# Causal masking of the mLSTM decay matrix moved from PSUM matmul accumulation to a GpSimd select after the exponential

A Trainium2 kernel in Tile, reviewed for correctness before it was run.

## The reference

~~~python
import jax
import jax.numpy as jnp
from jax import lax
import numpy as np
D_MODEL = 1024
BATCH = 1
SEQ = 256
DEPTH = 2
N_MIXERS = 2
EPS = 1e-6
A_HEADS = 16
A_GROUPS = 4
A_HEAD_DIM = 64
A_WIDTH = A_HEADS * A_HEAD_DIM
CMP_LEN = 32
CMP_STRIDE = 16
CMP_HIDDEN = 256
SLC_LEN = 64
SLC_TOP = 16
WIN = 512
Q_BLOCK = 64
A_KV_COLS = 6 * A_GROUPS * A_HEAD_DIM
A_SPLITS = (A_WIDTH, A_WIDTH + A_KV_COLS, A_WIDTH + A_KV_COLS + 3 * A_HEADS)
A_IN_COLS = 2 * A_WIDTH + A_KV_COLS + 3 * A_HEADS
B_HEADS = 8
B_QK_DIM = 128
B_V_DIM = 256
B_WIDTH = B_HEADS * B_V_DIM
B_QK_COLS = 2 * B_HEADS * B_QK_DIM
CONV_WIDTH = 4
CHUNK = 64
B_SPLITS = (B_QK_COLS, B_QK_COLS + B_WIDTH, B_QK_COLS + B_WIDTH + B_HEADS,
            B_QK_COLS + B_WIDTH + 2 * B_HEADS, B_QK_COLS + 2 * B_WIDTH + 2 * B_HEADS)
B_IN_COLS = B_QK_COLS + 3 * B_WIDTH + 2 * B_HEADS
kernel_name = 'nsa_mlstm_hybrid_block'
def rmsnorm(x, g):
    xf = x.astype(jnp.float32)
    xf = xf * lax.rsqrt(jnp.mean(xf * xf, axis=-1, keepdims=True) + EPS)
    return xf.astype(x.dtype) * g
def alibi_slopes(n):
    return jnp.asarray(2.0 ** (-8.0 * np.arange(1, n + 1) / n), jnp.float32)
def masked_probs(s, mask):
    s = jnp.where(mask, s, -jnp.inf)
    m = jnp.max(s, axis=-1, keepdims=True)
    m = jnp.where(jnp.isfinite(m), m, 0.0)
    p = jnp.exp(s - m)
    return p / jnp.maximum(jnp.sum(p, axis=-1, keepdims=True), 1e-30)
def selection_overlap(seq):
    n_cmp = seq // CMP_STRIDE - CMP_LEN // CMP_STRIDE + 1
    n_sel = seq // SLC_LEN
    c0 = np.arange(n_cmp)[:, None] * CMP_STRIDE
    s0 = np.arange(n_sel)[None, :] * SLC_LEN
    ov = np.clip(np.minimum(c0 + CMP_LEN, s0 + SLC_LEN) - np.maximum(c0, s0), 0, None)
    return jnp.asarray(ov / CMP_LEN, jnp.float32)
def compress_tokens(kv, pe, w1, b1, w2, b2):
    B, S, G, DH = kv.shape
    r = CMP_LEN // CMP_STRIDE
    n_chunk = S // CMP_STRIDE
    n_cmp = n_chunk - r + 1
    chunks = kv.reshape(B, n_chunk, CMP_STRIDE, G, DH)
    blocks = jnp.concatenate([chunks[:, i:i + n_cmp] for i in range(r)], axis=2) + pe[:, None, :]
    flat = blocks.transpose(0, 1, 3, 2, 4).reshape(B, n_cmp, G, CMP_LEN * DH)
    return jax.nn.gelu(flat @ w1 + b1) @ w2 + b2
def nsa_mixer(h, w_in, cmp_pe, cmp_w1, cmp_b1, cmp_w2, cmp_b2, w_out):
    B, S, _ = h.shape
    G, HG, DH = A_GROUPS, A_HEADS // A_GROUPS, A_HEAD_DIM
    f32 = jnp.float32
    scale = DH ** -0.5
    slopes = alibi_slopes(A_HEADS).reshape(G, HG)
    q, kv, gate_logits, z = jnp.split(h @ w_in, A_SPLITS, axis=-1)
    q = q.reshape(B, S, G, HG, DH)
    kv = kv.reshape(B, S, 6, G, DH)
    t = jnp.arange(S)
    k_cmp = compress_tokens(kv[:, :, 0], cmp_pe[0], cmp_w1[0], cmp_b1[0], cmp_w2[0], cmp_b2[0])
    v_cmp = compress_tokens(kv[:, :, 1], cmp_pe[1], cmp_w1[1], cmp_b1[1], cmp_w2[1], cmp_b2[1])
    n_cmp = k_cmp.shape[1]
    end_c = jnp.arange(n_cmp) * CMP_STRIDE + (CMP_LEN - 1)
    dist_c = (t[:, None] - end_c[None, :]).astype(f32)
    s_cmp = jnp.einsum('bsghd,bcgd->bghsc', q, k_cmp).astype(f32) * scale - slopes[:, :, None, None] * dist_c
    p_cmp = masked_probs(s_cmp, dist_c >= 0)
    o_cmp = jnp.einsum('bghsc,bcgd->bsghd', p_cmp.astype(v_cmp.dtype), v_cmp)
    n_sel = S // SLC_LEN
    n_top = min(SLC_TOP, n_sel)
    imp = jnp.einsum('bghsc,cj->bgsj', p_cmp, selection_overlap(S))
    blk = jnp.arange(n_sel)[None, :]
    cur = (t // SLC_LEN)[:, None]
    forced = (blk == 0) | (blk == cur) | (blk == cur - 1)
    score = jnp.where(forced, jnp.inf, jnp.where(blk <= cur, imp, -jnp.inf))
    _, sel_idx = lax.top_k(score, n_top)
    k_slc = kv[:, :, 2].reshape(B, n_sel, SLC_LEN, G, DH).transpose(0, 3, 1, 2, 4)
    v_slc = kv[:, :, 3].reshape(B, n_sel, SLC_LEN, G, DH).transpose(0, 3, 1, 2, 4)
    gather = jax.vmap(jax.vmap(lambda blocks, ix: blocks[ix]))
    pad = ((0, 0), (WIN, 0), (0, 0), (0, 0))
    k_win = jnp.pad(kv[:, :, 4], pad)
    v_win = jnp.pad(kv[:, :, 5], pad)
    n_qb = S // Q_BLOCK
    q_blocks = jnp.moveaxis(q.reshape(B, n_qb, Q_BLOCK, G, HG, DH), 1, 0)
    idx_blocks = jnp.moveaxis(sel_idx.reshape(B, G, n_qb, Q_BLOCK, n_top), 2, 0)
    def query_block(args):
        j, qb, ib = args
        q0 = j * Q_BLOCK
        tq = q0 + jnp.arange(Q_BLOCK)
        ks = gather(k_slc, ib)
        vs = gather(v_slc, ib)
        key_pos = ib[..., None] * SLC_LEN + jnp.arange(SLC_LEN)
        dist = (tq[None, None, :, None, None] - key_pos).astype(f32)[:, :, None]
        s = jnp.einsum('bqghd,bgqnkd->bghqnk', qb, ks).astype(f32) * scale - slopes[None, :, :, None, None, None] * dist
        p = masked_probs(s.reshape(B, G, HG, Q_BLOCK, -1), (dist >= 0).reshape(B, G, 1, Q_BLOCK, -1))
        o_s = jnp.einsum('bghqm,bgqmd->bqghd', p.astype(vs.dtype), vs.reshape(B, G, Q_BLOCK, -1, DH))
        kw = lax.dynamic_slice_in_dim(k_win, q0, WIN + Q_BLOCK, axis=1)
        vw = lax.dynamic_slice_in_dim(v_win, q0, WIN + Q_BLOCK, axis=1)
        kpos = q0 - WIN + jnp.arange(WIN + Q_BLOCK)
        dist_w = tq[:, None] - kpos[None, :]
        mask_w = (dist_w >= 0) & (dist_w < WIN) & (kpos[None, :] >= 0)
        s = jnp.einsum('bqghd,bkgd->bghqk', qb, kw).astype(f32) * scale - slopes[None, :, :, None, None] * dist_w.astype(f32)
        p = masked_probs(s, mask_w)
        o_w = jnp.einsum('bghqk,bkgd->bqghd', p.astype(vw.dtype), vw)
        return o_s, o_w
    o_slc, o_win = lax.map(query_block, (jnp.arange(n_qb), q_blocks, idx_blocks))
    o_slc = jnp.moveaxis(o_slc, 0, 1).reshape(B, S, G, HG, DH)
    o_win = jnp.moveaxis(o_win, 0, 1).reshape(B, S, G, HG, DH)
    gates = jax.nn.sigmoid(gate_logits).reshape(B, S, 3, G, HG, 1)
    o = gates[:, :, 0] * o_cmp + gates[:, :, 1] * o_slc + gates[:, :, 2] * o_win
    y = o.reshape(B, S, A_WIDTH) * jax.nn.silu(z)
    return y @ w_out
def causal_conv(x, w, b):
    C = x.shape[-1]
    y = lax.conv_general_dilated(x, w[:, None, :], window_strides=(1,), padding=[(CONV_WIDTH - 1, 0)],
                                 dimension_numbers=('NWC', 'WIO', 'NWC'), feature_group_count=C)
    return y + b
def mlstm_chunkwise(q, k, v, i_pre, log_f):
    B, H, S, DK = q.shape
    DV = v.shape[-1]
    N, L = S // CHUNK, CHUNK
    f32 = jnp.float32
    q = q.reshape(B, H, N, L, DK)
    k = k.reshape(B, H, N, L, DK)
    v = v.reshape(B, H, N, L, DV)
    i_pre = i_pre.reshape(B, H, N, L)
    b = jnp.cumsum(log_f.reshape(B, H, N, L), axis=-1)
    g = b[..., -1]
    a = g[..., None] - b + i_pre
    m_loc = jnp.max(a, axis=-1)
    w = jnp.exp(a - m_loc[..., None])
    c_loc = jnp.einsum('bhnlk,bhnlv->bhnkv', k * w[..., None], v)
    n_loc = jnp.einsum('bhnl,bhnlk->bhnk', w, k)
    def step(carry, xs):
        c_st, n_st, m_st = carry
        c_l, n_l, m_l, g_l = xs
        m_new = jnp.maximum(g_l + m_st, m_l)
        s_old = jnp.exp(g_l + m_st - m_new)
        s_new = jnp.exp(m_l - m_new)
        c_next = s_old[..., None, None] * c_st + s_new[..., None, None] * c_l
        n_next = s_old[..., None] * n_st + s_new[..., None] * n_l
        return (c_next, n_next, m_new), (c_st, n_st, m_st)
    init = (jnp.zeros((B, H, DK, DV), f32), jnp.zeros((B, H, DK), f32), jnp.zeros((B, H), f32))
    xs = (jnp.moveaxis(c_loc, 2, 0), jnp.moveaxis(n_loc, 2, 0), jnp.moveaxis(m_loc, 2, 0), jnp.moveaxis(g, 2, 0))
    _, (c_prev, n_prev, m_prev) = lax.scan(step, init, xs)
    c_prev = jnp.moveaxis(c_prev, 0, 2)
    n_prev = jnp.moveaxis(n_prev, 0, 2)
    m_prev = jnp.moveaxis(m_prev, 0, 2)
    causal = jnp.tril(jnp.ones((L, L), bool))
    log_d = jnp.where(causal, b[..., :, None] - b[..., None, :] + i_pre[..., None, :], -jnp.inf)
    m_inter = b + m_prev[..., None]
    m_j = jnp.maximum(jnp.max(log_d, axis=-1), m_inter)
    s = jnp.einsum('bhnjk,bhnsk->bhnjs', q, k) * jnp.exp(log_d - m_j[..., None])
    w_inter = jnp.exp(m_inter - m_j)
    num = jnp.einsum('bhnjs,bhnsv->bhnjv', s, v) + w_inter[..., None] * jnp.einsum('bhnjk,bhnkv->bhnjv', q, c_prev)
    den = jnp.sum(s, axis=-1) + w_inter * jnp.einsum('bhnjk,bhnk->bhnj', q, n_prev)
    h = num / jnp.maximum(jnp.abs(den), jnp.exp(-m_j))[..., None]
    return h.reshape(B, H, S, DV)
def mlstm_mixer(h, w_in, conv_w, conv_b, gate_b, head_g, w_out):
    B, S, _ = h.shape
    H, DK, DV = B_HEADS, B_QK_DIM, B_V_DIM
    f32 = jnp.float32
    qk, v, gi, gf, og, z = jnp.split(h @ w_in, B_SPLITS, axis=-1)
    qk = jax.nn.silu(causal_conv(qk, conv_w, conv_b))
    q, k = jnp.split(qk, 2, axis=-1)
    q = q.reshape(B, S, H, DK).transpose(0, 2, 1, 3).astype(f32)
    k = k.reshape(B, S, H, DK).transpose(0, 2, 1, 3).astype(f32) * (DK ** -0.5)
    v = v.reshape(B, S, H, DV).transpose(0, 2, 1, 3).astype(f32)
    i_pre = (gi + gate_b[0]).astype(f32).transpose(0, 2, 1)
    log_f = jax.nn.log_sigmoid((gf + gate_b[1]).astype(f32)).transpose(0, 2, 1)
    hh = mlstm_chunkwise(q, k, v, i_pre, log_f)
    hh = hh * lax.rsqrt(jnp.mean(hh * hh, axis=-1, keepdims=True) + EPS)
    hh = hh.transpose(0, 2, 1, 3).reshape(B, S, B_WIDTH).astype(h.dtype) * head_g
    y = jax.nn.sigmoid(og) * hh * jax.nn.silu(z)
    return y @ w_out
def setup_inputs(seed: int = 0) -> dict:
    key = jax.random.key(seed)
    ks = jax.random.split(key, 20)
    D = D_MODEL
    n_a = (DEPTH + 1) // 2
    n_b = DEPTH // 2
    def nrm(k, shape, s):
        return jax.random.normal(k, shape, jnp.float32) * s
    x = nrm(ks[0], (BATCH, SEQ, D), 1.0)
    c = nrm(ks[1], (BATCH, D), 1.0)
    ada_w = nrm(ks[2], (DEPTH, D, 3 * D), 0.3 * D ** -0.5)
    ada_b = nrm(ks[3], (DEPTH, 3 * D), 0.01)
    norm_g = 1.0 + nrm(ks[4], (DEPTH, D), 0.02)
    final_g = 1.0 + nrm(ks[5], (D,), 0.02)
    a_w_in = nrm(ks[6], (n_a, D, A_IN_COLS), D ** -0.5)
    a_cmp_pe = nrm(ks[7], (n_a, 2, CMP_LEN, A_HEAD_DIM), 0.1)
    a_cmp_w1 = nrm(ks[8], (n_a, 2, CMP_LEN * A_HEAD_DIM, CMP_HIDDEN), (CMP_LEN * A_HEAD_DIM) ** -0.5)
    a_cmp_b1 = nrm(ks[9], (n_a, 2, CMP_HIDDEN), 0.01)
    a_cmp_w2 = nrm(ks[10], (n_a, 2, CMP_HIDDEN, A_HEAD_DIM), CMP_HIDDEN ** -0.5)
    a_cmp_b2 = nrm(ks[11], (n_a, 2, A_HEAD_DIM), 0.01)
    a_w_out = nrm(ks[12], (n_a, A_WIDTH, D), A_WIDTH ** -0.5)
    b_w_in = nrm(ks[13], (n_b, D, B_IN_COLS), D ** -0.5)
    b_conv_w = nrm(ks[14], (n_b, CONV_WIDTH, B_QK_COLS), CONV_WIDTH ** -0.5)
    b_conv_b = nrm(ks[15], (n_b, B_QK_COLS), 0.01)
    b_i_bias = nrm(ks[16], (n_b, B_HEADS), 0.1)
    b_f_bias = jnp.linspace(3.0, 6.0, B_HEADS, dtype=jnp.float32)[None, :] + nrm(ks[17], (n_b, B_HEADS), 0.1)
    b_gate_b = jnp.stack([b_i_bias, b_f_bias], axis=1)
    b_head_g = 1.0 + nrm(ks[18], (n_b, B_WIDTH), 0.02)
    b_w_out = nrm(ks[19], (n_b, B_WIDTH, D), B_WIDTH ** -0.5)
    return {'x': x, 'c': c, 'ada_w': ada_w, 'ada_b': ada_b, 'norm_g': norm_g, 'final_g': final_g,
            'a_w_in': a_w_in, 'a_cmp_pe': a_cmp_pe, 'a_cmp_w1': a_cmp_w1, 'a_cmp_b1': a_cmp_b1,
            'a_cmp_w2': a_cmp_w2, 'a_cmp_b2': a_cmp_b2, 'a_w_out': a_w_out,
            'b_w_in': b_w_in, 'b_conv_w': b_conv_w, 'b_conv_b': b_conv_b, 'b_gate_b': b_gate_b,
            'b_head_g': b_head_g, 'b_w_out': b_w_out}
def reference(x, c, ada_w, ada_b, norm_g, final_g,
              a_w_in, a_cmp_pe, a_cmp_w1, a_cmp_b1, a_cmp_w2, a_cmp_b2, a_w_out,
              b_w_in, b_conv_w, b_conv_b, b_gate_b, b_head_g, b_w_out):
    for i in range(DEPTH):
        shift, scale, gate = jnp.split(c @ ada_w[i] + ada_b[i], 3, axis=-1)
        h = rmsnorm(x, norm_g[i]) * (1.0 + scale[:, None, :]) + shift[:, None, :]
        li = i // N_MIXERS
        if i % N_MIXERS == 0:
            y = nsa_mixer(h, a_w_in[li], a_cmp_pe[li], a_cmp_w1[li], a_cmp_b1[li],
                          a_cmp_w2[li], a_cmp_b2[li], a_w_out[li])
        else:
            y = mlstm_mixer(h, b_w_in[li], b_conv_w[li], b_conv_b[li], b_gate_b[li],
                            b_head_g[li], b_w_out[li])
        x = x + gate[:, None, :] * y
    return rmsnorm(x, final_g)
_drawn_inputs = setup_inputs
def setup_inputs(seed=0):
    import zlib
    import numpy as np
    out = dict(_drawn_inputs(seed))
    spreads = {}
    factors = {'ada_b': 8.0,
     'norm_g': 8.0,
     'final_g': 7.202,
     'a_cmp_pe': 7.765,
     'a_cmp_b1': 21.575,
     'a_cmp_b2': 42.338,
     'b_conv_b': 200.0,
     'b_head_g': 136.634}
    for name, (base, spread) in spreads.items():
        noise = np.random.default_rng([zlib.crc32(name.encode()), seed]).standard_normal(out[name].shape)
        drawn = base * np.exp(spread * noise) if base else spread * noise
        out[name] = jnp.asarray(drawn.astype(out[name].dtype))
    for name, factor in factors.items():
        out[name] = (out[name] * factor).astype(out[name].dtype)
    return out
~~~

## The kernel before

This version passed the check below.

Parts that the change does not touch are left out, as marked.

~~~python
import numpy as np
import concourse.bacc as bacc
import concourse.bass as bass
import concourse.tile as tile
from concourse import mybir
from concourse.bass_utils import run_bass_kernel_spmd
F32 = mybir.dt.float32
F32R = mybir.dt.float32r
BF16 = mybir.dt.bfloat16
I32 = mybir.dt.int32
AF = mybir.ActivationFunctionType
OP = mybir.AluOpType
AX = mybir.AxisListType
P = 128
SEQ = 256
D = 1024
KC = D // P
SLOPES = [float(np.float32(2.0 ** (-8.0 * h / 16))) for h in range(1, 17)]
BIG = 1e32
class Kernel:
    def __init__(self, nc, tc, t):
        self.nc, self.tc, self.t = nc, tc, t
        self.names = 0
    def nm(self, base):
        self.names += 1
        return f"{base}_{self.names}"
    def bank(self, i):
        return self.pp.tile([P, 512], F32, name=self.nm("bank"), tag=f"b{i}", bufs=1)
    def T(self, pool, shape, dt=F32, tag=None, bufs=1):
        tag = tag or self.nm("one")
        return pool.tile(shape, dt, name=self.nm(tag), tag=tag, bufs=bufs)
    RAW = 10
    WBUF = 6
    def stream_init(self):
        self.queue, self.loaded, self.pos, self.rpos = [], 0, 0, 0
        self.homes, self.guests, self.guests_in = {}, {}, False
        self.raws, self.parts, self.used, self.live = {}, {}, set(), []
        self.explicit, self.spare = False, {}
        self.mpos, self.pending = 0, []
    def add(self, kind, shape, src):
# ... lines 41 to 53 left out
    def _load_one(self):
# ... lines 55 to 61 left out
        else:
            raw = self.pw.tile([P, 1024], F32, name=self.nm("raw"), tag="raw", bufs=self.RAW)
# ... lines 64 to 71 left out
    def take_raw(self, count):
# ... lines 73 to 83 left out
        return out
    def take(self, hold=False):
        while self.queue[self.pos][0] is None:
            self.pos += 1
# ... lines 88 to 115 left out
    def part_tiles(self, m):
        if m in self.spare:
            return self.spare[m]
        return [self.pw.tile([P, 1024], F32R, name=self.nm(tag), tag=tag, bufs=self.WBUF) for tag in ("wh", "wl")]
# ... lines 120 to 166 left out
    def rms_rsqrt(self, ss, n, bias=None):
        nc, pc = self.nc, self.pc
        bias = self.eps if bias is None else bias
        S = lambda tag: self.T(pc, [P, 2], tag=tag, bufs=2)[:, :n]
# ... lines 171 to 190 left out
    def build(self):
        nc, tc = self.nc, self.tc
        with (
            tc.tile_pool(name="pc", bufs=1) as self.pc,
            tc.tile_pool(name="pw", bufs=1) as self.pw,
            tc.tile_pool(name="pp", bufs=1, space=bass.MemoryType.PSUM) as self.pp,
        ):
            with tc.tile_pool(name="p1", bufs=1) as self.p1:
                self.setup()
                self.layer1()
            with tc.tile_pool(name="p2", bufs=1) as self.p2:
                self.layer2()
    def warm(self, n, i=7):
        b = self.bank(i)
        for _ in range(n):
            self.nc.tensor.matmul(b, self.still[:, 0:P], self.still, start=True, stop=True)
    def setup(self):
        nc, t, pc = self.nc, self.t, self.pc
        tokens = self.T(pc, [P, 2, D + 32])
        self.x = tokens[:, :, 0:D]
        self.hh = self.T(pc, [P, KC, SEQ], F32R)
        self.hl = self.T(pc, [P, KC, SEQ], F32R)
        self.pca = self.T(pc, [P, 96])
        self.given = tokens[:, 0, D:]
        nc.sync.dma_start(tokens[:, 0], t["tokens"][0])
        nc.sync.dma_start(tokens[:, 1, 0:D], t["tokens"][1, :, 0:D])
        g = nc.gpsimd
        still = self.still = self.T(self.p1, [P, 512], BF16, tag="y32", bufs=2)
        nc.vector.memset(still, 0.0)
        self.warm(7)
        self.eps = self.T(pc, [P, 1])
        g.memset(self.eps, 1e-6)
        self.ones1 = self.T(self.p1, [P, 1])
        g.memset(self.ones1, 1.0)
        self.ident = self.T(pc, [P, P])
        g.memset(self.ident, 0.0)
        g.affine_select(self.ident, self.ident, pattern=[[-1, P]], compare_op=OP.not_equal, fill=1.0, base=0, channel_multiplier=1)
        self.sel = self.T(pc, [P, P])
        nc.vector.memset(self.sel, 0.0)
        for j in range(4):
            nc.vector.memset(self.sel[32 * j : 32 * j + 1], 1.0)
        early = self.T(self.p1, [P, 1216], tag="PcT")
        c = self.compress = early[:, 512:1216]
        self.b1bc, self.b2v = c[:, 0:256], c[:, 256:320]
        self.w2k = c[:, 320:576].rearrange("p (a j d) -> p a j d", a=2, j=2)
        self.w2v = c[:, 576:704].rearrange("p (a d) -> p a d", a=2)
        self.pcb = self.T(pc, [P, 96])
        self.bif = self.T(pc, [8, 2])
        self.int1 = self.T(pc, [P, 8], I32)
        self.intm = self.T(pc, [P, 8], I32)
        self.dm = self.T(self.p1, [P, 4, SEQ])
        g.iota(self.dm[:, 0], pattern=[[-1, SEQ]], base=P, channel_multiplier=1, allow_small_or_imprecise_dtypes=True)
        g.affine_select(self.dm[:, 0], self.dm[:, 0], pattern=[[-1, SEQ]], compare_op=OP.is_ge, fill=64 * BIG, base=P, channel_multiplier=1)
        self.dc = early[:, 0:512].rearrange("p (a i g s) -> p a i g s", a=2, i=4, g=4)
        slopes = tokens[:, 1, D : D + 16]
        for i in range(16):
            g.memset(slopes[:, i : i + 1], SLOPES[i % 4 * 4 + i // 4])
        for a in range(2):
            g.iota(self.dc[:, a].rearrange("p i g s -> p (i g) s"), pattern=[[0, 16], [-16, 16]], base=P * a - 31, channel_multiplier=1, allow_small_or_imprecise_dtypes=True)
            flat = self.dc[:, a].rearrange("p i g s -> p (i g) s")
            g.tensor_tensor(flat, flat, slopes.unsqueeze(2).to_broadcast([P, 16, 16]), op=OP.mult)
            g.affine_select(self.dc[:, a].rearrange("p i g s -> p (i g) s"), self.dc[:, a].rearrange("p i g s -> p (i g) s"), pattern=[[0, 16], [-16, 16]], compare_op=OP.is_ge, fill=BIG, base=P * a - 31, channel_multiplier=1)
        self.mask = self.T(pc, [P, P], BF16)
        self.identb = self.T(pc, [P, P], BF16)
        self.selh = self.T(pc, [P, 8], F32R)
        nc.vector.tensor_copy(self.selh, self.ident[:, 32:40])
        self.identr = self.T(self.p1, [P, P], F32R)
        nc.vector.tensor_copy(self.identr, self.ident)
        nc.vector.tensor_copy(self.selh[0:8], self.ident[0:8, 0:8])
    def late_constants(self):
        g = self.nc.gpsimd
        g.memset(self.int1, 1)
        g.memset(self.intm, 0x7FFFFFFF)
        m32 = self.T(self.p1, [P, P])
        g.memset(m32, 0.0)
        g.affine_select(m32, m32, pattern=[[1, P]], compare_op=OP.is_ge, fill=-1e30, base=0, channel_multiplier=-1)
        g.tensor_copy(self.mask, m32)
        g.tensor_copy(self.identb, self.ident)
    def small_loads(self):
        nc, t = self.nc, self.t
        self.first_small = [(self.pca[:, 32:89], t["second"])]
        self.small = [(self.bif, t["gate_b"]), (self.pcb, t["mixer"]), (self.compress, t["compress"])]
    def layer1(self):
        nc, t, pc, p1 = self.nc, self.t, self.pc, self.p1
        ident = self.ident
        self.stream_init()
        place = [[] for _ in range(KC)]
        def ada(kk):
            self.cols_stream(kk)
            if kk:
                tag, bufs = {3: ("KH", 1), 4: ("KL", 1), 7: ("KH", 1)}.get(kk, ("Q", 4))
                for n in range(2):
                    self.homes[len(self.queue) - 2 + n] = tag, n if bufs == 1 else 0, bufs
        def weights(kk, kind):
            c0, c1 = (0, 1024) if kind == "q" else (1024, 1792)
            place[kk].append(len(self.queue))
            self.add(kind, [P, c1 - c0], t["start"][kk, :, c0:c1])
        ada(0)
        for kk in range(KC - 1):
            weights(kk, "q")
            weights(kk, "s")
            ada(kk + 1)
        for kind in "sq":
            weights(KC - 1, kind)
        self.opening = place[0][0], place[1][0]
        def hidden(u):
            for j in range(2):
                self.add(None, [P, 4, 256], t["hidden"][2 * u + j])
        for kk in range(KC):
            self.add("s", [P, 816], t["keys"][kk])
        self.hidden_stream = hidden
        self.stream_rest()
        self.small_loads()
        with self.tc.manual_schedule(engines={mybir.EngineType.PE, mybir.EngineType.Activation, mybir.EngineType.DVE, mybir.EngineType.Pool, mybir.EngineType.SP}):
            self.first_phase(place)
            self.nsa(self.acc)
            self.boundary()
    def first_phase(self, place):
        nc, pc, p1, ident = self.nc, self.pc, self.p1, self.ident
        self.explicit = True
        pca = self.pca
        nc.vector.tensor_copy(pca[:, 0:32], self.given)
        self.crep = self.T(pc, [P, KC, 32])
        nc.vector.tensor_copy(self.crep, pca[:, 0:8].unsqueeze(2).to_broadcast([P, 8, 32]))
        nc.vector.scalar_tensor_tensor(pca[:, 24:32], pca[:, 24:32], 1.0, pca[:, 8:16], op0=OP.add, op1=OP.mult)
        self.cbc = self.T(p1, [P, D])
        wide = [self.bank(5 + 2 * h) for h in range(2)]
        for h in range(2):
            for k in range(4):
                nc.tensor.matmul(wide[h][:, k * P : k * P + P], pca[:, 4 * h + k : 4 * h + k + 1].to_broadcast([P, P]), ident, start=True, stop=True, skip_group_check=True)
        nc.vector.tensor_copy(self.cbc[:, 0:512], wide[0])
        self.warm(1, 6)
        xT = self.T(p1, [P, KC, SEQ], tag="xT")
        ss = self.T(p1, [P, 2], tag="ss2")
        nc.scalar.activation(ss[:, 0:1], self.eps, AF.Sqrt)
        xn = [self.T(p1, [P, D], tag=tag) for tag in ("KH", "KL")]
        for a in range(2):
# ... lines 328 to 358 left out
        def transposed(kc, n, b):
            b = b.rearrange("p (k m) -> p k m", k=n)
            for k in range(n):
                for a in range(2):
                    nc.tensor.transpose(b[:, k, a * P : a * P + P], xn[a][:, (kc + k) * P : (kc + k) * P + P], ident)
            return xT[:, kc : kc + n], b
        def parameters():
            nc.vector.scalar_tensor_tensor(pca[:, 80:88], pca[:, 80:88], 1.0, pca[:, 64:72], op0=OP.add, op1=OP.mult)
        def proj(kk):
            cols = ((8, 0), (6, 4)) if kk < KC - 1 else ((6, 4), (8, 0))
            parts = [self.take(hold=n > 0) for n in range(2)]
            for i, m in ((0, 0), (0, 1), (0, 2), (1, 0), (1, 2), (1, 1)) if kk < KC - 1 else ((0, 0), (0, 1), (0, 2), (1, 0), (1, 1), (1, 2)):
# ... lines 371 to 373 left out
                for ch in range(n):
                    out = acc[c0 + ch // 2][:, (ch % 2) * 256 : (ch % 2) * 256 + 256]
                    nc.tensor.matmul(out, w[:, ch * P : ch * P + P], h[:, kk], start=(kk == 0 and m == 0 and ch % 2 == 0), stop=(kk == 7 and m == 2), skip_group_check=True)
                    yield
        cols = self.T(pc, [P, 2], tag="cols", bufs=4)
# ... lines 379 to 381 left out
        for b in range(2):
            nc.tensor.matmul(ones[b][:, b : b + 1], A0[b], self.sel[:, 0:1], start=True, stop=True, skip_group_check=True)
        copies = [transposed(1, 2, self.bank(4))]
        for b in range(2):
# ... lines 386 to 438 left out
    def evac_cmp(self, acc, vector=False):
        nc, p1 = self.nc, self.p1
        E = self.T(p1, [P, 4, 17, 8], tag="tz", bufs=2)
# ... lines 442 to 451 left out
    def embed(self, n, o):
        F = self.F[n, o] = self.T(self.p1, [P, 8, 4, 16], tag="Pr", bufs=4)
        pe = self.pca[:, 32 + 16 * n + 8 * o : 40 + 16 * n + 8 * o]
        self.nc.vector.tensor_tensor(F.rearrange("p u g s -> p g s u"), self.E[n][:, :, o : 16 + o], pe.unsqueeze(1).unsqueeze(1).to_broadcast([P, 4, 16, 8]), op=OP.add)
    def dup_split(self, K, br, acc):
        nc = self.nc
        KH, KL = K
# ... lines 459 to 467 left out
    def gemm_tok(self, out, wh, wl, kk, a, first, last):
        nc = self.nc
        sl = slice(a * P, a * P + P)
        nc.tensor.matmul(out, self.hh[:, kk, sl], wh, start=first, stop=False, skip_group_check=True)
        nc.tensor.matmul(out, self.hh[:, kk, sl], wl, start=False, stop=False, skip_group_check=True)
        nc.tensor.matmul(out, self.hl[:, kk, sl], wh, start=False, stop=last, skip_group_check=True)
    def nsa(self, acc):
        nc, t, p1, pc, ident = self.nc, self.t, self.p1, self.pc, self.ident
        KH, KL = self.KH, self.KL
        V = self.V = [self.T(p1, [P, 2, SEQ]) for _ in range(2)]
        G = self.G = self.T(p1, [P, 2, 48])
        self.gate0, self.cols1 = self.T(pc, [P, D], tag="gate"), {}
        Q = self.Q = []
# ... lines 481 to 526 left out
    ORDER = """
# ... lines 528 to 539 left out
    def attention(self, hidden_block):
        nc, t, p1, pc, ident = self.nc, self.t, self.p1, self.pc, self.ident
        KH, KL, Q, G = self.KH, self.KL, self.Q, self.G
        st, PT, F, B, W = {}, {}, {}, {}, {}
        T = lambda shape, dt=F32, **kw: self.T(p1, shape, dt, **kw)
# ... lines 545 to 564 left out
        def turned():
            b = self.bank(3)
            for k in range(2):
                nc.tensor.transpose(b[:, k * P : k * P + P], W["h1"][:, k * P : k * P + P], ident)
            h = self.T(pc, [P, 512], tag="adaA", bufs=2)
            hk = W["hk"] = h[:, 0:128].rearrange("p (k m) -> p k m", k=2)
# ... lines 571 to 573 left out
            for k in range(2):
                nc.vector.tensor_copy(hv[:, k], bv[:, k, 1].rearrange("p (g s) -> p g s", g=4).unsqueeze(2).to_broadcast([P, 4, 2, 16]))
        def second():
            kb = B["kb"] = self.bank(7)
            for k in range(2):
                nc.tensor.matmul(kb[:, 0:64], self.w2k[:, k].rearrange("p a d -> p (a d)"), W["hk"][:, k], start=(k == 0), stop=(k == 1))
            for k in range(2):
                nc.tensor.matmul(kb[:, 64:128], W["hv"][:, k].rearrange("p g r s -> p (g r s)"), self.w2v[:, k], start=(k == 0), stop=(k == 1), skip_group_check=True)
            W["Kc"], W["Vc"] = T([P, 4, 32]), T([P, 4, 64], tag="y32", bufs=2)
            nc.gpsimd.memset(W["Kc"], 0.0)
# ... lines 584 to 596 left out
        def cscores(n):
            b = B["cs", n] = self.bank(3 + 2 * n)
            for i in (2 * n, 2 * n + 1):
                for g in range(4):
                    nc.tensor.matmul(b[32 * g : 32 * g + 32, (i % 2) * SEQ : (i % 2) * SEQ + SEQ], W["Kc"][:, g], Q[i][:, g].bitcast(F32), start=True, stop=True, skip_group_check=True, tile_position=(0, 32 * g))
        def ccopy(n):
            s = W["St", n] = T([P, 2, SEQ], tag="y32", bufs=2)
            for i in range(2):
                copy(s[:, i], B["cs", n][:, i * SEQ : i * SEQ + SEQ], scale=SLOPES[2 * n + i])
        def ctokens(a):
            b = B["ct", a] = self.bank(3 + 3 * a)
            for i in range(4):
                nc.tensor.transpose(b[:, i * P : i * P + P], W["St", i // 2][:, i % 2, a * P : a * P + P], ident)
        def cdist(a):
            if not a:
                W["Tc"], W["mn"] = T([P, 2, 16, 16], tag="tz", bufs=2), T([P, 32])
            nc.vector.tensor_tensor(W["Tc"][:, a].rearrange("p (i g) s -> p i g s", i=4), B["ct", a].rearrange("p (i g s) -> p i g s", i=4, g=4)[:, :, :, 0:16], self.dc[:, a], op=OP.add)
        def cexp():
            mn, Tf = W["mn"], W["Tc"].rearrange("p a h s -> p (a h) s")
            nc.vector.tensor_reduce(mn, Tf, axis=AX.X, op=OP.min)
            nc.vector.scalar_tensor_tensor(mn, mn, 1e29, mn, op0=OP.is_lt, op1=OP.mult)
            nc.vector.tensor_tensor(Tf, Tf, mn.unsqueeze(2).to_broadcast([P, 32, 16]), op=OP.subtract)
            nc.scalar.activation(Tf, Tf, AF.Exp, scale=-1.0)
        def cprobs():
# ... lines 621 to 625 left out
            nc.vector.tensor_tensor(by, by, G[:, :, 0:16].rearrange("p a (g i) -> p a i g", g=4), op=OP.mult)
            nc.vector.tensor_tensor(Tf, Tf, mn.unsqueeze(2).to_broadcast([P, 32, 16]), op=OP.mult)
        def cparts(a):
            p = W["Pc", a] = self.T(pc, [P, 16, 2, 16], F32R, tag="adaA", bufs=2)
# ... lines 630 to 685 left out
        def turn(n, j, br):
            b = B["T", br] = self.bank(5 + br)
            for k in range(3):
                nc.tensor.transpose(b[:, k * P : k * P + P], st[n][0][j][:, br, k * P : k * P + P], ident)
        def turn_copy(n, j, br):
            pt = PT[n, j, br] = T([P, 384], tag="PT", bufs=8)
            copy(pt, B["T", br][:, 0:384])
        def values(n):
# ... lines 694 to 697 left out
            for br in range(2):
                for k in range(2):
                    for j in range(2):
                        g = 2 * gp + j
                        oo = o[64 * j : 64 * j + 64, P * k : SEQ]
                        rhs = PT[n, j, br][:, 0:256] if k == 0 else PT[n, j, br][:, 256:384]
                        nc.tensor.matmul(oo, self.V[br][:, k, 64 * g : 64 * g + 64], rhs, start=(gp == br == k == 0), stop=False, skip_group_check=True, tile_position=(0, 64 * j))
        def compressed(i):
            for gp in range(2):
                for m, v in enumerate(self.Vc):
                    nc.tensor.matmul(self.ob[:, gp * SEQ : gp * SEQ + SEQ], v[:, 2 * gp : 2 * gp + 2].rearrange("p g d -> p (g d)"), self.PcT[:, i], start=False, stop=(m == 1), skip_group_check=True)
        def gated(i):
            y = W["y", i] = T([P, 2, SEQ], tag="y32", bufs=2)
# ... lines 711 to 722 left out
        def rows_copy():
            A = self.T(pc, [P, 512], tag="adaA", bufs=2)
# ... lines 725 to 740 left out
        def out_mm(k, wh, wl, a, c0, c1, out):
            yh, yl = Q[k // 2][:, k % 2], Q[k // 2][:, 2 + k % 2]
            sl = slice(a * P, a * P + P)
            for m, (l, w) in enumerate(((yh, wh), (yh, wl), (yl, wh))):
                nc.tensor.matmul(out, l[:, sl], w[:, c0:c1], start=(k == 0 and m == 0), stop=(k == 7 and m == 2), skip_group_check=True)
        self.out_mm = out_mm
        def out_part(k):
# ... lines 748 to 866 left out
    def gate_rows(self, l, n, out, bi):
# ... lines 868 to 873 left out
        A = self.T(self.pc, [P, 512], tag="adaA", bufs=2)
# ... lines 875 to 878 left out
        nc.vector.tensor_copy(out[:, 512 * n : 512 * n + 512], bank)
    def out_proj(self, pieces, N, parts, rows, pin=False):
        nc = self.nc
        def mm(k, wh, wl, a, c0, c1, out, pin=False):
            yh, yl = rows(k)
            sl = slice(a * P, a * P + P)
            for m, (l, w) in enumerate(((yh, wh), (yh, wl), (yl, wh))):
                ins = nc.tensor.matmul(out, l[:, sl], w[:, c0:c1], start=(k == 0 and m == 0), stop=(k == N - 1 and m == 2), skip_group_check=True)
                if pin:
                    self.tc.keep_in_program_order(ins)
# ... lines 889 to 917 left out
    def boundary(self):
        self.turn()
        self.explicit = False
    def turn(self):
        nc, pc, p1, pieces = self.nc, self.pc, self.p1, self.pieces
# ... lines 923 to 948 left out
        def transposed(a):
            for k4 in range(2):
                b = self.bank(4 - 4 * a + k4)
                h32[a, k4] = b, self.T(p1, [P, 544], tag="tz", bufs=2)[:, :512].rearrange("p (k m) -> p k m", k=4)
                for k in range(4):
                    nc.tensor.transpose(b[:, k * P : k * P + P], xn[a, k4][:, k * P : k * P + P], self.ident)
        def modulate(a):
            for k4 in range(2):
# ... lines 957 to 975 left out
        def products(out, blocks, a, n, ms=range(3)):
            per = 1024 // n
            for m in ms:
                for k0, (wh, wl) in blocks:
                    for k in range(min(per, KC - k0)):
                        l, w = ((self.hh, wh), (self.hl, wh), (self.hh, wl))[m if n == 512 else (0, 2, 1)[m]]
                        nc.tensor.matmul(out, l[:, k0 + k, a * P : a * P + P], w[:, k * n : k * n + n], start=(k0 + k == 0 and m == 0),
                                         stop=(k0 + k == KC - 1 and m == 2), skip_group_check=True)
        held[2] = self.take()
        for n in range(4):
# ... lines 986 to 1041 left out
        products(vs[0], w[1:], 0, 512, (2,))
        modulate(1)
        rounded(1)
        rest(1, 0)
        rest(1, 1)
        lo(5)
        w.append((4, self.take(hold=True)))
        products(vs[0], w[2:], 0, 512, (0, 1))
        products(bs[1][:, 0:272], first, 1, 272)
        GT = self.T(pc, [P, 2, 16])
        for a in range(2):
            nc.vector.tensor_copy(GT[:, a], bs[a][:, 256:272])
        def todo():
            products(vs[0], w[2:], 0, 512, (2,))
            w.append((6, self.take(hold=True)))
            products(vs[0], w[3:], 0, 512)
            products(vs[1], w, 1, 512)
        self.begun = (bs, GT), (vs, todo)
    def tok_unit(self, outs, chunkwise=False):
        n = int(outs[0].shape[1])
        per = 1024 // n
        held = []
        for k0 in range(0, KC, per):
            w = self.take(hold=bool(held))
            todo = [(a, w, k0 + k, k) for a in range(2) for k in range(min(per, KC - k0))]
            if chunkwise:
                held += [x for x in todo if x[0]]
                todo = [x for x in todo if not x[0]]
            if k0 + per >= KC:
                todo += held
            for a, (hi, lo), kk, k in todo:
                sl = slice(k * n, k * n + n)
                self.gemm_tok(outs[a], hi[:, sl], lo[:, sl], kk, a, first=(kk == 0), last=(kk == KC - 1))
    def ws_unit(self, b):
        for k in range(2):
            wh, wl = self.take()
            for ch in range(2):
                for k4 in range(4):
                    sl = slice(k4 * 256 + ch * P, k4 * 256 + ch * P + P)
                    self.gemm_ws(b[:, ch * 256 : ch * 256 + 256], wh[:, sl], wl[:, sl], 4 * k + k4, first=(k == 0 and k4 == 0 and ch == 0), last=(k == 1 and k4 == 3))
    def next_bank(self):
        self.units = getattr(self, "units", -1) + 1
        return self.bank((6, 7, 4, 5, 0, 1)[self.units % 6])
    def layer2(self):
        nc, t, pc, p2, ident = self.nc, self.t, self.pc, self.p2, self.ident
        pcb = self.pcb
        g = nc.gpsimd
        V = self.T(p2, [P, 2, 8, 258], F32R, tag="V")
        VL = [self.T(p2, [P, 2, 258], F32R, tag=f"num{h}") for h in range(8)]
        NUM = {}
        den = self.T(p2, [P, 2, 8])
        g.memset(V.bitcast(F32)[:, :, :, 256:258], 1.0)
        for h in range(8):
            g.memset(VL[h].bitcast(F32)[:, :, 256:258], 0.0)
        def values(a, hs, src):
            nc.scalar.activation(V[:, a, hs, 0:256], src, AF.Copy)
            for j, h in enumerate(range(8)[hs]) if isinstance(hs, slice) else ((None, hs),):
                s = src if j is None else src[:, j]
                nc.vector.tensor_sub(VL[h][:, a, 0:256], s, V[:, a, h, 0:256].bitcast(F32))
        mask, identb, selh = self.mask, self.identb, self.selh
        def v_unit(h, n):
            if n == 1:
                b = self.next_bank()
                self.tok_unit([b[:, a * 256 : a * 256 + 256] for a in range(2)], chunkwise=True)
                values(slice(0, 2), h, b.rearrange("p (a d) -> p a d", a=2))
                return
            bs = [self.next_bank() for _ in range(2)]
            self.tok_unit(bs)
            for a in range(2):
                values(a, slice(h, h + 2), bs[a].rearrange("p (h d) -> p h d", h=2))
        (bs, GT), (vs, todo) = self.begun
        for a in range(2):
            values(a, 7, bs[a][:, 0:256])
        todo()
        for a in range(2):
            values(a, slice(0, 2), vs[a].rearrange("p (h d) -> p h d", h=2))
        rows = self.T(p2, [8, 9, SEQ], tag="QK")
        gi, xf, e, u, sp, d, ones, Fc, M = [rows[:, n] for n in range(9)]
        nM = self.T(p2, [P, 384], F32R)
        GF = self.T(p2, [P, 2, 2, 8])
        g.memset(ones, 1.0)
        g.memset(nM.bitcast(F32), 0.0)
        bg, bt = self.bank(2), self.bank(3)
        with self.tc.high_priority():
            for a in range(2):
                for n in range(2):
                    c = n * SEQ + a * P
                    nc.tensor.transpose(bg[0:8, c : c + P], GT[:, a, 8 * n : 8 * n + 8], ident)
            nc.vector.tensor_scalar(xf, bg[0:8, SEQ:], self.bif[:, 1:2], None, op0=OP.add)
            nc.vector.tensor_scalar(gi, bg[0:8, 0:SEQ], self.bif[:, 0:1], None, op0=OP.add)
            nc.scalar.activation(e, xf, AF.Abs)
            nc.scalar.activation(e, e, AF.Exp, scale=-1.0)
            nc.vector.tensor_scalar(u, e, 1.0, None, op0=OP.add)
            nc.scalar.activation(sp, u, AF.Ln)
            nc.vector.scalar_tensor_tensor(d, u, -1.0, e, op0=OP.add, op1=OP.subtract)
            nc.vector.reciprocal(u, u)
            nc.vector.tensor_tensor(d, d, u, op=OP.mult)
            nc.vector.tensor_sub(sp, sp, d)
            nc.vector.scalar_tensor_tensor(sp, xf, 0.0, sp, op0=OP.min, op1=OP.subtract)
            nc.vector.tensor_tensor_scan(Fc, ones, sp, 0.0, OP.mult, OP.add)
            nc.vector.tensor_sub(gi, gi, Fc)
            nc.vector.tensor_tensor_scan(M, ones, gi, 0.0, OP.mult, OP.max)
            nc.vector.tensor_scalar(nM[0:8, 0:SEQ], M, -1.0, None, op0=OP.mult)
            nc.vector.scalar_tensor_tensor(nM[32:40, 0:SEQ], M, -1.0, nM[0:8, 0:SEQ].bitcast(F32), op0=OP.mult, op1=OP.subtract)
            nc.vector.tensor_copy(nM[0:40, SEQ:384], nM[0:40, P:SEQ].bitcast(F32))
            for a in range(2):
                nc.tensor.transpose(bt[:, 8 * a : 8 * a + 8], gi[:, a * P : a * P + P], ident[:8, :8])
            nc.vector.tensor_copy(GF[:, 0].rearrange("p a h -> p (a h)"), bt[:, 0:16])
        DT = self.T(p2, [P, 8, 384], tag="DT")
        with self.tc.high_priority():
            for h in range(8):
                b = self.bank(2 + h % 2)
                nc.tensor.matmul(b[:, 0:384], selh[:, h : h + 1].to_broadcast([P, P]), nM, start=True, stop=False, skip_group_check=True)
                nc.tensor.matmul(b[:, 0:P], identb, mask, start=False, stop=False, skip_group_check=True)
                nc.tensor.matmul(b[:, SEQ:384], identb, mask, start=False, stop=True, skip_group_check=True)
                nc.scalar.activation(DT[:, h, 0:SEQ], b[:, 0:SEQ], AF.Exp, bias=GF[:, 0, 0, h : h + 1])
                last = nc.scalar.activation(DT[:, h, SEQ:384], b[:, SEQ:384], AF.Exp, bias=GF[:, 0, 1, h : h + 1])
        v_unit(2, 2)
        nc.vector.tensor_tensor(M, M, Fc, op=OP.add)
        nc.vector.tensor_scalar(M, M, -88.0, None, op0=OP.max)
        last = nc.scalar.activation(M, M, AF.Exp, scale=-1.0)
        b = self.bank(2)
        for a in range(2):
            nc.tensor.transpose(b[:, 8 * a : 8 * a + 8], M[:, a * P : a * P + P], ident[:8, :8])
        nc.vector.tensor_copy(GF[:, 1].rearrange("p a h -> p (a h)"), b[:, 0:16])
        QK = self.T(p2, [P, 16, SEQ], tag="QK")
        ss = self.T(p2, [P, 2, 8])
        def conv_unit(c):
            b = self.next_bank()
            self.ws_unit(b)
            acc = self.T(p2, [P, 2, SEQ], tag="conv", bufs=2)
            for j in range(2):
                ch = 2 * c + j
                nc.scalar.activation(acc[:, j], b[:, SEQ * j : SEQ * j + SEQ], AF.Identity, bias=pcb[:, 64 + ch : 65 + ch], scale=pcb[:, 48 + ch : 49 + ch])
            for s in range(1, 4):
                for j in range(2):
                    ch = 2 * c + j
                    w = pcb[:, 16 * (3 - s) + ch : 16 * (3 - s) + ch + 1]
                    nc.vector.scalar_tensor_tensor(acc[:, j, s:], b[:, SEQ * j : SEQ * j + SEQ - s], w, acc[:, j, s:], op0=OP.mult, op1=OP.add)
            with self.tc.issue_after(last.ins):
                nc.scalar.activation(QK[:, 2 * c : 2 * c + 2], acc, AF.Silu)
        def head(h):
            b = self.bank(2 + h % 2)
            q, k = QK[:, h], QK[:, 8 + h]
            nc.tensor.matmul(b[:, 0:SEQ], k[:, 0:P], q, start=True, stop=True)
            nc.tensor.matmul(b[:, SEQ:384], k[:, P:SEQ], q[:, P:SEQ], start=True, stop=True)
            pt = DT[:, h]
            nc.vector.scalar_tensor_tensor(pt, b[:, 0:384], 128.0 ** -0.5, pt, op0=OP.mult, op1=OP.mult)
            ph = self.T(p2, [P, 384], F32R, tag="ph", bufs=2)
            pl = self.T(p2, [P, 384], F32R, tag="pl", bufs=2)
            nc.scalar.activation(ph, pt, AF.Copy)
            nc.vector.tensor_sub(pl, pt, ph.bitcast(F32))
            n0, n1 = self.bank(4 + 2 * (h % 2)), self.bank(5 + 2 * (h % 2))
            for n, terms in ((n0, ((0, 0),)), (n1, ((P, 0), (SEQ, 1)))):
                todo = [x for c, a in terms for x in ((ph, c, V[:, a, h]), (ph, c, VL[h][:, a]), (pl, c, V[:, a, h]))]
                for m, (w, c, v) in enumerate(todo):
                    nc.tensor.matmul(n[:, 0:258], w[:, c : c + P], v, start=(m == 0), stop=(m == len(todo) - 1))
            NUM[h] = self.T(p2, [P, 2, 258], tag=f"num{h}")
            for a, n in enumerate((n0, n1)):
                nc.vector.tensor_copy(NUM[h][:, a, 0:256], n[:, 0:256])
                nc.vector.tensor_copy(den[:, a, h : h + 1], n[:, 256:257])
                junk = self.T(p2, [P, SEQ], tag="sqj", bufs=2)
                nc.scalar.activation(junk, NUM[h][:, a, 0:256], AF.Square, accum_out=ss[:, a, h : h + 1])
        rf = self.T(p2, [P, 2, 8])
        def factor(b4):
            hs = slice(4 * b4, 4 * b4 + 4)
            S = lambda tag: self.T(p2, [P, 2, 4], tag=tag, bufs=2)
            dn, v = S("dn"), S("fv")
            nc.vector.scalar_tensor_tensor(dn, den[:, :, hs], -1.0, den[:, :, hs], op0=OP.mult, op1=OP.max)
            nc.vector.tensor_tensor(dn, dn, GF[:, 1, :, hs], op=OP.max)
            nc.vector.reciprocal(dn, dn)
            nc.vector.tensor_tensor(v, ss[:, :, hs], dn, op=OP.mult)
            nc.vector.tensor_tensor(v, v, dn, op=OP.mult)
            nc.vector.tensor_scalar(v, v, 1.0 / 256, 1e-6, op0=OP.mult, op1=OP.add)
            y = self.rsqrt(pc, v.rearrange("p a h -> p (a h)"), 8)
            nc.vector.tensor_tensor(rf[:, :, hs], dn, y.rearrange("p (a h) -> p a h", a=2), op=OP.mult)
        for h in range(4):
# ... lines 1219 to 1232 left out
        def z_post(n, tg, bs):
# ... lines 1234 to 1244 left out
            return sz
        def y_unit(h, y, bi=6, pin=False):
            b = self.bank(bi)
            for c in range(2):
                for a in range(2):
                    ins = nc.tensor.transpose(b[:, c * SEQ + a * P : c * SEQ + a * P + P], y[:, a, 256 * (h % 2) + c * P : 256 * (h % 2) + c * P + P], ident)
                    if pin:
                        self.tc.keep_in_program_order(ins)
# ... lines 1253 to 1269 left out
        yl = self.T(p2, [P, 16, SEQ], F32R, tag="V")
        late = self.T(p2, [P, 3, D], tag="DT")
        finalg, xo = late[:, 0], late[:, 1:3]
        nc.gpsimd.dma_start(finalg, t["final_g"].partition_broadcast(P))
# ... lines 1274 to 1294 left out
        def finish(y):
            w = {}
            top = len(self.queue) - 16
            def products(a, ks, c0, c1, out, k0=0):
                for k in ks:
                    for m, (l, v) in enumerate(((yh, w[k][0]), (yh, w[k][1]), (yl, w[k][0]))):
                        self.tc.keep_in_program_order(nc.tensor.matmul(out, l[:, k, a * P : a * P + P], v[:, c0:c1], start=(k == k0 and m == 0), stop=(k == 15 and m == 2), skip_group_check=True))
            self.residual(p2, self.gate1, 1, *pieces[1][1])
            for k in range(8, 12):
# ... lines 1304 to 1308 left out
            for m in (14, 15):
                self.spare[top + m] = [self.pw.tile([P, 1024], F32R, name=self.nm("late"), tag="raw", bufs=self.RAW) for _ in range(2)]
# ... lines 1311 to 1384 left out
    def gemm_ws(self, out, wh, wl, kk, first, last, skip=True):
        nc = self.nc
        nc.tensor.matmul(out, wh, self.hh[:, kk], start=first, stop=False, skip_group_check=skip)
        nc.tensor.matmul(out, wh, self.hl[:, kk], start=False, stop=False, skip_group_check=skip)
        nc.tensor.matmul(out, wl, self.hh[:, kk], start=False, stop=last, skip_group_check=skip)
    def ada_cols(self, raws, g0, b0, s0, s, bi, tag, w):
        nc, pca = self.nc, self.pca
# ... lines 1392 to 1394 left out
        A = self.T(self.pc, [P, 512], tag="adaA", bufs=2)
        nc.vector.tensor_copy(A[:, :n], bank[:, :n])
        return self.ada_sums(A, g0, b0, s0, s, bi, tag, w)
    def ada_sums(self, A, g0, b0, s0, s, bi, tag, w, full=False):
        nc, pca = self.nc, self.pca
        n = 2 * w * P
        bank = self.bank(bi)
        for k in range(2 * w):
            nc.tensor.transpose(bank[:, k * P : k * P + P], A[:, k * P : k * P + P], self.ident)
        cols = self.T(self.pc, [P, 2 * w], tag=tag, bufs=4)
        rows = bank[:, :n].rearrange("p (k j) -> p k j", j=P) if full else bank[:, :n].rearrange("p (k j r) -> p k j r", j=4, r=32)[:, :, :, 0]
# ... lines 1406 to 1415 left out
def build(nc, tc, arrays):
    t = {}
    for name, a in arrays.items():
        t[name] = nc.dram_tensor("in_" + name, a.shape, F32, kind="ExternalInput").ap()
    t["out"] = nc.dram_tensor("out", (1, SEQ, D), F32, kind="ExternalOutput").ap()
    Kernel(nc, tc, t).build()
def layout(inputs):
# ... lines 1423 to 1435 left out
    out["compress"] = np.concatenate([
        np.repeat(a["a_cmp_b1"][0], 64, axis=0), np.tile(a["a_cmp_b2"][0, 1], (P, 1)),
# ... lines 1438 to 1454 left out
def kernel(**inputs):
    arrays = layout(inputs)
    nc = bacc.Bacc("TRN2", target_bir_lowering=False, num_devices=1, dynamic_dma_scratch_size=4096)
    with tile.TileContext(nc, schedule_with_timeline_sim=True) as tc:
        build(nc, tc, arrays)
# ... lines 1460 to 1462 left out
~~~

## The change

The decay matrix of the mLSTM layer was masked by accumulating a -1e30 upper triangle into PSUM with two bf16 identity matmuls per head, ahead of the exponential. The new version applies Exp to the unmasked exponent and then zeroes the non-causal entries of all eight heads with two `affine_select` instructions on GpSimd. This removes sixteen matmuls from TensorE, and also the `mask` and `identb` constants with the Pool work that built them. The kept entries receive the same exponent as before.

~~~diff
--- before.py
+++ after.py
@@ -249,10 +249,8 @@
             g.iota(self.dc[:, a].rearrange("p i g s -> p (i g) s"), pattern=[[0, 16], [-16, 16]], base=P * a - 31, channel_multiplier=1, allow_small_or_imprecise_dtypes=True)
             flat = self.dc[:, a].rearrange("p i g s -> p (i g) s")
             g.tensor_tensor(flat, flat, slopes.unsqueeze(2).to_broadcast([P, 16, 16]), op=OP.mult)
             g.affine_select(self.dc[:, a].rearrange("p i g s -> p (i g) s"), self.dc[:, a].rearrange("p i g s -> p (i g) s"), pattern=[[0, 16], [-16, 16]], compare_op=OP.is_ge, fill=BIG, base=P * a - 31, channel_multiplier=1)
-        self.mask = self.T(pc, [P, P], BF16)
-        self.identb = self.T(pc, [P, P], BF16)
         self.selh = self.T(pc, [P, 8], F32R)
         nc.vector.tensor_copy(self.selh, self.ident[:, 32:40])
         self.identr = self.T(self.p1, [P, P], F32R)
         nc.vector.tensor_copy(self.identr, self.ident)
@@ -260,13 +258,8 @@
     def late_constants(self):
         g = self.nc.gpsimd
         g.memset(self.int1, 1)
         g.memset(self.intm, 0x7FFFFFFF)
-        m32 = self.T(self.p1, [P, P])
-        g.memset(m32, 0.0)
-        g.affine_select(m32, m32, pattern=[[1, P]], compare_op=OP.is_ge, fill=-1e30, base=0, channel_multiplier=-1)
-        g.tensor_copy(self.mask, m32)
-        g.tensor_copy(self.identb, self.ident)
     def small_loads(self):
         nc, t = self.nc, self.t
         self.first_small = [(self.pca[:, 32:89], t["second"])]
         self.small = [(self.bif, t["gate_b"]), (self.pcb, t["mixer"]), (self.compress, t["compress"])]
@@ -1097,9 +1090,9 @@
             nc.scalar.activation(V[:, a, hs, 0:256], src, AF.Copy)
             for j, h in enumerate(range(8)[hs]) if isinstance(hs, slice) else ((None, hs),):
                 s = src if j is None else src[:, j]
                 nc.vector.tensor_sub(VL[h][:, a, 0:256], s, V[:, a, h, 0:256].bitcast(F32))
-        mask, identb, selh = self.mask, self.identb, self.selh
+        selh = self.selh
         def v_unit(h, n):
             if n == 1:
                 b = self.next_bank()
                 self.tok_unit([b[:, a * 256 : a * 256 + 256] for a in range(2)], chunkwise=True)
@@ -1150,13 +1143,13 @@
         DT = self.T(p2, [P, 8, 384], tag="DT")
         with self.tc.high_priority():
             for h in range(8):
                 b = self.bank(2 + h % 2)
-                nc.tensor.matmul(b[:, 0:384], selh[:, h : h + 1].to_broadcast([P, P]), nM, start=True, stop=False, skip_group_check=True)
-                nc.tensor.matmul(b[:, 0:P], identb, mask, start=False, stop=False, skip_group_check=True)
-                nc.tensor.matmul(b[:, SEQ:384], identb, mask, start=False, stop=True, skip_group_check=True)
+                nc.tensor.matmul(b[:, 0:384], selh[:, h : h + 1].to_broadcast([P, P]), nM, start=True, stop=True)
                 nc.scalar.activation(DT[:, h, 0:SEQ], b[:, 0:SEQ], AF.Exp, bias=GF[:, 0, 0, h : h + 1])
                 last = nc.scalar.activation(DT[:, h, SEQ:384], b[:, SEQ:384], AF.Exp, bias=GF[:, 0, 1, h : h + 1])
+        for c in (0, SEQ):
+            g.affine_select(DT[:, :, c : c + P], DT[:, :, c : c + P], pattern=[[0, 8], [1, P]], compare_op=OP.is_ge, fill=0.0, base=0, channel_multiplier=-1)
         v_unit(2, 2)
         nc.vector.tensor_tensor(M, M, Fc, op=OP.add)
         nc.vector.tensor_scalar(M, M, -88.0, None, op0=OP.max)
         last = nc.scalar.activation(M, M, AF.Exp, scale=-1.0)
~~~

## The check

The check is the build for the chip, then a run in the instruction-level simulator with its race detector on. The run must end, and the outputs must be finite and agree with the reference within bounds. The ways it can end:

A. it passes
B. a data race: two accesses to the same memory (SBUF, PSUM or DRAM) that nothing orders, a PSUM bank conflict among them
C. a semaphore race: a wait that different increments can meet, or an increment or clear that is not ordered with a wait and can change what the wait sees
D. deadlock or hang: instructions wait on each other for ever, whether the build finds the cycle, the simulator stops, or the run times out
E. NaN or inf turns up in an output or on the way
F. wrong values: finite, but they differ from the reference by more than the check allows
G. a read of memory that was never written or still holds another tile's data, or an access out of bounds
H. the build refuses the kernel: no space, an operand or instruction that the hardware rules do not allow, or a check of the builder such as low-precision accumulation
I. the chip stops the program with an error

## The review, before the run

**Geometry, safe.** `pattern=[[0, 8], [1, P]]`, `channel_multiplier=-1`, `is_ge` keeps an entry where column − partition ≥ 0.
- For `c = 0` this is query j ≥ key s, with both in 0..127.
- For `c = SEQ`, columns 256..383 hold queries 128..255 against keys 128..255, so the same test applies.
- Columns 128..255 pair keys 0..127 with later queries and need no mask.
- The deleted `m32` used the same predicate.

**Ordering, safe.** ScalarE writes `DT[:, h, ...]`, GpSimd rewrites it in place, and `head(h)` reads `pt = DT[:, h]` on VectorE. All three go through one Tile tile, so the RAW and WAW dependencies are tracked. The selects follow all sixteen activations and precede every `head` call in program order. `last` still names a valid activation before `issue_after` uses it.

**PSUM, safe.** Banks 2 and 3 alternate over eight heads. Each head now has one matmul with `start=True, stop=True` over columns 0..383, and both activations read only written columns. No group stays open. GpSimd touches only `DT`, which is in SBUF, so the rule that GpSimd cannot access PSUM is not broken.

**Space and names, safe as shown.** Three tiles disappear and none is added. `g` is defined in `layer2`. No visible use of `mask` or `identb` remains.

**Kept values, safe.** The removed matmuls added exact zeros there. `nM` still carries its high and low parts on rows 0..7 and 32..39, with `selh` summing them.

**Discarded values: the least trusted place.** The exponent at (s, j) is `gi[s] - M[j]`. After `nc.vector.tensor_sub(gi, gi, Fc)`, `gi` is the input gate minus the cumulative log forget gate. `M` is a running maximum seeded with 0. For s ≤ j the exponent is at most about 0. For s > j nothing bounds it, because `M[j]` has not seen `gi[s]`. The old -1e30 hid that region before Exp. Now Exp sees it raw.

The inputs give the size:
- `norm_g` is multiplied by 8, so h has rms near 8 × 1.05 ≈ 8.4. With `b_w_in` of std 1/32 over 1024 terms, the gate pre-activations have std around 8.4.
- The forget bias is only 3 to 6. The mean of −log_sigmoid for N(3, 8.4) is about 8.4·0.374 − 3·0.36 ≈ 2.1 per token, and for bias 6 about 1.2.
- Over 127 tokens, −Fc rises by roughly 150 to 260. At s = 127, j = 0 the exponent is therefore of that order, plus an input gate of std about 8.
- fp32 Exp overflows just above 88.7, which is reached about 45 to 75 tokens above the diagonal. A large part of each upper triangle is affected.
- Token correlation after layer 0 could shift single heads. Eight heads all staying below 88 over both diagonal blocks is very unlikely.

`nc.scalar.activation(DT[:, h, 0:SEQ], b[:, 0:SEQ], AF.Exp, ...)` therefore writes inf into `DT`, and likewise for columns 256..383. The subsequent `affine_select` is a select, so the zeros would replace the infs and the final output could still agree. However, a simulator that rejects non-finite values on the way stops at the activation or at the select's read.

The rest of the kernel avoids infinities deliberately. Its masks fill with `BIG = 1e32` or `64 * BIG`, and `M` is clamped with `-88.0` before `exp(-M)`. The change drops that protection for this one Exp.

The remaining doubt is whether a transient inf in SBUF is tolerated. If it is, the version passes.

Chances: A 29%, B 1%, C 1%, D 2%, E 62%, F 2%, G 1%, H 2%, I 0%.

Forecast: E

## The result

The version produced NaN or inf.

~~~text
NonfiniteError: dt.float32@bank_539_2667_set:[[512, 128], [1, 256]]_acted has 3038 nonfinite elements, 9.271240234375%
~~~

## Why

**Which instruction.** The tool reports `[[512, 128], [1, 256]]` of a `bank` tile, with the suffix `_acted`. That reads as the result of an activation over 128 partitions and 256 columns of a PSUM bank. The matching line in the changed region is `nc.scalar.activation(DT[:, h, 0:SEQ], b[:, 0:SEQ], AF.Exp, bias=GF[:, 0, 0, h : h + 1])`. Its sibling over `b[:, SEQ:384]` is 128 columns wide and would not give this shape. Other activations in the kernel have the same shape, but they are untouched and passed before.

**Why it overflows.** The exponent for key s and query j is `gi[s] - M[j]`. By then `gi` is the input gate minus the cumulative log forget gate, from `nc.vector.tensor_sub(gi, gi, Fc)`. `M` is its running maximum, seeded with 0, from `nc.vector.tensor_tensor_scan(M, ones, gi, 0.0, OP.mult, OP.max)`.

For s ≤ j, `M[j]` already covers `gi[s]`, so the exponent is at most about 0. For s > j it does not, and `Fc` keeps falling. The exponent then grows with s − j until fp32 Exp overflows near 88.7.

The old `nc.tensor.matmul(b[:, 0:P], identb, mask, ...)` added -1e30 to exactly those entries before Exp, which made them 0. The new version runs Exp on the bare exponent.

**Does the count fit?** 128 × 256 is 32768, and 3038 / 32768 is the printed 9.271240234375%. Columns 128..255 meet only earlier keys and stay bounded, so the overflow belongs in the 128 × 128 diagonal block. Its strict triangle s > j holds 8128 entries, and 3038 is 37% of them. A triangle with 77 or 78 rows holds 3003 or 3081 entries. That corresponds to overflow starting about 50 tokens off the diagonal, or roughly 1.8 per token, in line with a forget gate drifting by 1 to 2 per token.

**Order of events.** The `g.affine_select(...)` with `fill=0.0` comes after all sixteen activations. The check objects to the activation's own result, so the select cannot help.

**Repair.** No repair is shown. Undoing the change, with the two mask matmuls per head and the constants `mask` and `identb` back and the selects gone, gives the earlier version, which passed. This cures the fault, because no infinity is formed.

A smaller one that keeps the select is to cap the exponent before Exp (not run):

~~~python
nc.vector.tensor_scalar(DT[:, h, 0:SEQ], b[:, 0:SEQ], GF[:, 0, 0, h : h + 1], 80.0, op0=OP.add, op1=OP.min)
nc.scalar.activation(DT[:, h, 0:SEQ], DT[:, h, 0:SEQ], AF.Exp)
~~~

The block `SEQ:384` needs the same with `GF[:, 0, 1, h : h + 1]`. Kept exponents lie near or below 0, so the cap leaves them alone. Exp of 80 is finite, and the select then zeroes it. The price is two VectorE instructions per head. Masking in the bank from GpSimd is not open: the Trainium skill (PSUM — Partial Sum Buffer) says that engine cannot reach PSUM.

The select's pattern, the dropped `skip_group_check=True` and the removed Pool work play no part in the fault.

**Not settled.** The message does not say which head failed, nor how the other block or heads behave. It also does not show whether the final output would have been right had the infinities been tolerated.

## On a chip

Nothing shown ran on a chip. By the code, the infinities lie only where `affine_select` writes 0.0 before `head` reads `DT`, so a true select would leave finite, probably correct values and mainly the checker objects. What the chip's Exp returns beyond overflow and how its select treats an infinity are not shown.

## The review in hindsight

The review was right. The deciding step was "For s > j nothing bounds it, because `M[j]` has not seen `gi[s]`", followed by sizing the drift from `norm_g` and the forget bias. It predicted overflow about 45 to 75 tokens above the diagonal, and the tool's 3038 elements correspond to about 50.

It also separated two questions: whether the final output would still be right, and whether an infinity appears on the way. It then placed the infinity at the activation, ahead of the select. The share left for a pass rested on whether a transient infinity in SBUF is tolerated. The listed outcome "in an output or on the way" already pointed against that.

No real flaw shows in the argument.

## What to carry to other kernels

When a mask moves from before an exponential to after it, bound the exponent on the entries to be thrown away as well as on those that are kept. A running maximum bounds only positions it has already seen; on the other side of the diagonal a cumulative gate can grow past fp32 Exp's limit near 88.7. A later select cannot undo an infinity that the check sees at the activation, so cap or mask the exponent first.
